# A change to a kernel

A Trainium2 kernel in raw Bass. Each change is traced through the code before it is run; then its result is given, and at the end why.

## The inputs

From the reference program:

~~~python
D_MODEL = 2048
BATCH = 1
SEQ = 256
DEPTH = 2
DEC_BATCH = 8
DEC_SEQ = 4
PAST_LEN = 2048
PAGE_SIZE = 128
EXPAND = 2
D_INNER = EXPAND * D_MODEL
N_AB = (DEPTH + 1) // 2
N_C = DEPTH // 2
CHUNK = 64
EPS = 1e-6
GLA_WIDTH = D_INNER // 2
GLA_HEADS = 4
GLA_DK = GLA_WIDTH // 2 // GLA_HEADS
GLA_DV = GLA_WIDTH // GLA_HEADS
GLA_QK = GLA_HEADS * GLA_DK
GLA_LOWRANK = 16
GLA_GATE_TEMP = 16.0
ML_WIDTH = D_INNER // 2
ML_HEADS = 4
ML_DK = ML_WIDTH // 2 // ML_HEADS
ML_DV = ML_WIDTH // ML_HEADS
ML_QK = ML_HEADS * ML_DK
ML_CONV = 4
AB_SPLITS = (GLA_QK, GLA_QK, GLA_WIDTH, GLA_WIDTH, GLA_LOWRANK,
             ML_QK, ML_QK, ML_WIDTH, ML_WIDTH, ML_WIDTH, ML_HEADS, ML_HEADS)
AB_IN = 2 * GLA_QK + 2 * GLA_WIDTH + GLA_LOWRANK + 2 * ML_QK + 3 * ML_WIDTH + 2 * ML_HEADS
SSD_HEAD_DIM = 64
SSD_HEADS = D_INNER // SSD_HEAD_DIM
SSD_GROUPS = 8
SSD_HPG = SSD_HEADS // SSD_GROUPS
SSD_STATE = 128
SSD_CONV = 4
SSD_CONV_DIM = D_INNER + 2 * SSD_GROUPS * SSD_STATE
~~~

The reference program's inputs, by name, type and shape:

~~~text
x_prompt: float32 [1, 256, 2048]
x_sample: float32 [8, 4, 2048]
state_gla: float32 [1, 8, 4, 256, 512]
state_mlstm_c: float32 [1, 8, 4, 256, 512]
state_mlstm_n: float32 [1, 8, 4, 256]
state_mlstm_m: float32 [1, 8, 4]
state_mlstm_conv: float32 [1, 8, 3, 2048]
state_ssm: float32 [1, 8, 64, 64, 128]
state_ssm_conv: float32 [1, 8, 3, 6144]
norm_ab: float32 [1, 2048]
w_in_ab: float32 [1, 2048, 14360]
gla_w_a2: float32 [1, 16, 1024]
gla_b_a: float32 [1, 1024]
gla_norm: float32 [1, 2048]
mlstm_conv_w: float32 [1, 4, 2048]
mlstm_conv_b: float32 [1, 2048]
mlstm_b_i: float32 [1, 4]
mlstm_b_f: float32 [1, 4]
mlstm_norm: float32 [1, 2048]
w_out_ab: float32 [1, 4096, 2048]
norm_c: float32 [1, 2048]
w_in_c: float32 [1, 2048, 10304]
ssd_conv_w: float32 [1, 4, 6144]
ssd_conv_b: float32 [1, 6144]
ssd_dt_bias: float32 [1, 64]
ssd_a_log: float32 [1, 64]
ssd_d: float32 [1, 64]
ssd_norm: float32 [1, 4096]
w_out_c: float32 [1, 4096, 2048]
final_norm: float32 [2048]
~~~

## The kernel

This version passes the check below. Parts that the changes do not touch are left out, as marked.

~~~python
from contextlib import ExitStack
import concourse.bass as bass
import numpy as np
from concourse import mybir
from concourse.alu_op_type import AluOpType as ALU
F32 = mybir.dt.float32
F32R = mybir.dt.float32r
U32 = mybir.dt.uint32
ACT = mybir.ActivationFunctionType
P = 128
D = 2048
TP, NB, TD = 256, 8, 4
TS = NB * TD
PAIR = 2 * TD
T = TP + TS
S0 = TP
KT = D // P
HD = 4
DK, DV = 256, 512
GW = 256
UK = 4
UNITS = 4
RAW = 4
EPS = 1e-6
CH = 64
SSD_H, SSD_P, SSD_N, SSD_G = 64, 64, 128, 8
CT = 48
C_NAB, C_NC, C_FN, C_GN, C_MN, C_BA, C_MCB = 0, 16, 32, 48, 64, 80, 88
C_MCW, C_SN, C_D = 128, 192, 224
C_SCW, C_SCB = 256, 512
def scw_col(tap):
    return C_SCW + (tap // 2) * 128 + (tap % 2) * CT
class Steps:
    def __init__(self, eng, sem):
        self.eng, self.sem, self.n = eng, sem, 0
    def then_wait(self, ins):
        ins.then_inc(self.sem, 1)
        self.n += 1
        self.eng.wait_ge(self.sem, self.n)
    def restart(self):
        self.eng.sem_clear(self.sem)
        self.n = 0
class Core:
    def __init__(self, nc, ctx):
        self.nc, self.ctx = nc, ctx
        sb, ps = self.sb, self.ps
        self.xn_hi = sb("xn_hi", [P, KT, T], F32R)
        self.xn_lo = sb("xn_lo", [P, KT, T], F32R)
        self.w_raw = sb("w_raw", [P, RAW, UK, GW])
        self.w_hi = sb("w_hi", [P, UNITS, UK, GW], F32R)
        self.w_lo = sb("w_lo", [P, UNITS, UK, GW], F32R)
# ... lines 52 to 56 left out
        self.pmask, self.pseg, self.pair = sb("placed_mask", [P, TS]), sb("placed_seg", [P, NB]), sb("pair_of_batch", [P, 2])
        self.fold = sb("fold", [P, TS])
        self.keep = sb("keep", [P, T])
        self.parT = sb("parT", [P, 640])
        self.bank = [ps(f"bank{i}", [P, 512]) for i in range(8)]
    def sb(self, name, shape, dt=F32, ctx=None):
        return (ctx or self.ctx).enter_context(self.nc.sbuf_tensor(name, shape, dt))
    def ps(self, name, shape):
# ... lines 65 to 75 stand in the diff
    act.activation(core.w_hi[:, j], core.w_raw[:, j % RAW], ACT.Copy).then_inc(ws["hi"], 1)
def split_lo_unit(dve, core, ws, quad, j):
    dve.wait_ge(ws["hi"], quad * UNITS + (j + 1))
    dve.tensor_tensor(core.w_lo[:, j], core.w_raw[:, j % RAW], core.w_hi[:, j].bitcast(F32),
                      ALU.subtract).then_inc(ws["split"], 1)
def project_unit(pe, core, ws, quad, j, hi, lo, kt0, banks, first, last):
    pe.wait_ge(ws["split"], quad * UNITS + (j + 1 + RAW))
    for m in range(2):
        for kk in range(UK):
            k = kt0 + UK * j + kk
            col = slice(P * m, P * m + P)
            f = first and j == 0 and kk == 0
            e = last and j == UNITS - 1 and kk == UK - 1
            pe.matmul(banks[m][:, 0:T], core.w_hi[:, j, kk, col], hi[:, k], start=f, stop=False)
# ... lines 90 to 95 stand in the diff
def split_lo(dve, core, ws, quad):
    for j in range(UNITS):
        split_lo_unit(dve, core, ws, quad, j)
def rsqrt_act(act, out, var, steps):
    steps.then_wait(act.activation(out, var, ACT.Ln))
    return act.activation(out, out, ACT.Exp, scale=-0.5)
def rsqrt_newton(dve, r, var, tmp, steps):
    steps.then_wait(dve.tensor_tensor(tmp, r, r, ALU.mult))
    steps.then_wait(dve.scalar_tensor_tensor(tmp, tmp, -0.5, var, ALU.mult, ALU.mult))
    return dve.scalar_tensor_tensor(r, tmp, 1.5, r, ALU.add, ALU.mult)
def samples(ap, width=TD):
    return ap.rearrange("p (b t) -> p b t", t=width)
def samples2(ap, width=TD):
    return ap.rearrange("p k (b t) -> p k b t", t=width)
class NormJob:
    def __init__(self, core, sem, tag, xT, wcol, sq, var, r, tmp, y=None):
        self.core, self.xT, self.wcol, self.y = core, xT, wcol, y
        self.sq, self.var, self.r, self.tmp = sq, var, r, tmp
        self.ready, self.squared, self.scaled, self.high, self.var_ok, self.r0, self.done, self.sq_free, self.total = (
            sem(f"{tag}_{n}") for n in "x_ready squared scaled high variance r_first normed sq_free total".split())
        self.root = sem(f"{tag}_root")
        self.stored = [sem(f"{tag}_x_stored{q}") for q in range(KT // 4)]
    def store(self, sp, dst, q):
        sp.wait_ge(self.ready, 4 * q + 4)
        sp.dma_start(dst[:, 4 * q:4 * q + 4], self.xT[:, 4 * q:4 * q + 4]).then_inc(self.stored[q], 16)
# ... lines 121 to 139 left out
    def vector_columns(self, dve, bank, steps):
        var, r = self.var[:, 0:6], self.r[:, 0:6]
        dve.wait_ge(self.total, 1)
        dve.tensor_scalar(var, bank[:, 0:6], 1.0 / D, EPS, ALU.mult, ALU.add).then_inc(self.var_ok, 1)
        dve.wait_ge(self.r0, 1)
        rsqrt_newton(dve, r, var, self.var[:, 16:22], steps).then_inc(self.root, 1)
# ... lines 146 to 148 left out
    def tensor_total(self, pe, bank):
        pe.wait_ge(self.sq_free, KT)
        pe.matmul(bank[:, 0:T], self.core.ones[:], self.tmp[:], start=True, stop=True).then_inc(self.total, 1)
    def scalar_r(self, act, steps, then=None):
        act.wait_ge(self.var_ok, 1)
        rsqrt_act(act, self.r[:], self.var[:], steps).then_inc(self.r0, 1)
        if then is not None:
            then()
        if self.y is None:
            for i in range(0, KT, 4):
                act.wait_ge(self.scaled, i // 4 + 1)
                act.activation(self.core.xn_hi[:, i:i + 4], self.xT[:, i:i + 4], ACT.Copy).then_inc(self.high, 1)
    def vector(self, dve, bank, steps, between=None):
# ... lines 162 to 182 left out
    def rest(self, dve, k):
        c = self.core
        dve.wait_ge(self.high, k // 4 + 1)
        dve.tensor_tensor(c.xn_lo[:, k:k + 4], self.xT[:, k:k + 4], c.xn_hi[:, k:k + 4].bitcast(F32), ALU.subtract
                          ).then_inc(self.done, 1)
def gate_product(pe, core, hi, lo, out, normed, done):
    for k in range(KT):
        if k % 4 == 0:
            pe.wait_ge(normed, k // 4 + 1)
        pe.matmul(out, hi[:, k], core.xn_hi[:, k], start=k == 0, stop=False)
        pe.matmul(out, hi[:, k], core.xn_lo[:, k], start=False, stop=False)
        ins = pe.matmul(out, lo[:, k], core.xn_hi[:, k], start=False, stop=k == KT - 1)
    ins.then_inc(done, 1)
def gate_weights(core, ctx):
    return [core.sb("gate_" + n, [P, KT, 96], d, ctx) for n, d in (("w", F32), ("w_hi", F32R), ("w_lo", F32R))]
def raw_high(act, core, xT, wcol, k):
    return act.activation(core.xn_hi[:, k], xT[:, k], ACT.Copy, scale=core.parT[:, wcol + k:wcol + k + 1])
def raw_low(dve, core, xT, wcol, k):
    return dve.scalar_tensor_tensor(core.xn_lo[:, k], xT[:, k], core.parT[:, wcol + k:wcol + k + 1],
                                    core.xn_hi[:, k].bitcast(F32), ALU.mult, ALU.subtract)
RAWQ = 2
def setup(nc, core, io, scr, ws, gw, first, r):
    with ExitStack() as tmp:
        sb = lambda n, s, d=F32: core.sb(n, s, d, tmp)
        sem = lambda n: nc.alloc_semaphore(name="su_" + n)
        xr = sb("x_rows", [P, 3, D])
        xT = sb("su_xT", [P, KT, T])
        par = sb("par_rows", [P, 5, P])
# ... lines 211 to 213 left out
        sq, var, t1 = sb("su_sq", [P, KT, T]), sb("su_var", [P, T]), sb("su_t", [P, T])
        x_in = [sem(f"x_in{q}") for q in range(4)]
        stored = [sem(f"x_stored{q}") for q in range(4)]
# ... lines 217 to 221 left out
        B = core.bank
# ... lines 223 to 239 left out
        def _(sp):
# ... lines 241 to 251 left out
            for quad in range(2, RAWQ + 2):
                for j in range(UNITS):
                    c0 = 2048 + (quad - 2) * GW if quad < 4 else 4096
# ... lines 255 to 307 left out
            dve.sem_inc(ws["split"], RAW)
# ... lines 309 to 353 left out
            act.sem_inc(ws["used"], UNITS)
# ... lines 355 to 399 left out
        def _(pe):
# ... lines 401 to 414 left out
            def total(half):
# ... lines 416 to 447 left out
    return dict(hist=sb("ml_history", [P, 16, 24]),
                acol=sb("ml_a_cols", [P, 3, 4]), dcol=sb("ml_decay_cols", [NB, 4]),
                nrow=sb("ml_n_rows", [NB, 4 * DK]), nT=sb("ml_nT", [P, 8, NB]), front=sb("proj_front", [P, 4, T]), root=sb("first_root", [P, T]))
# ... lines 451 to 453 left out
        self.core, self.io, self.out, self.scr, self.g = core, io, out, scr, g
# ... lines 455 to 476 left out
        out, scr, m = self.out, self.scr, self.m
# ... lines 478 to 485 left out
    def scalar(self, act, at, st):
        if at == (2, 0):
            act.wait_ge(self.fu_d, 1)
            st.then_wait(act.activation(self.fa[:], self.fr[:], ACT.Abs))
            st.then_wait(act.activation(self.fa[:], self.fa[:], ACT.Exp, scale=-1.0))
            act.activation(self.fa[:], self.fa[:], ACT.Ln, bias=1.0).then_inc(self.fl_d, 1)
        if at == (3, 0):
            act.wait_ge(self.u_d, 8)
            st.then_wait(act.activation(self.au[:], self.mn[:], ACT.Abs))
        if at == (3, 1):
            st.then_wait(act.activation(self.au[:], self.au[:], ACT.Exp, scale=-1.0))
            act.wait_ge(self.rows_d, 1)
            act.activation(self.dex[:], self.R[:, R_DEC:R_N], ACT.Exp).then_inc(self.dx_d, 1)
        if at == (3, 2):
            act.activation(self.au[:], self.au[:], ACT.Ln, bias=1.0).then_inc(self.sp_d, 1)
    def tensor(self, pe, at):
        core, B = self.core, self.core.bank
# ... lines 503 to 524 left out
        core, g, B = self.core, self.g, self.core.bank
# ... lines 526 to 576 left out
            dve.tensor_copy(g["hist"][:].rearrange("p t c -> p (t c)"), B[5][:, 0:384])
# ... lines 578 to 587 left out
def ab_mixers(nc, core, io, out, scr, g, ws):
    with ExitStack() as tmp:
        sb = lambda n, s, d=F32: core.sb(n, s, d, tmp)
        sem = lambda n: nc.alloc_semaphore(name="ab_" + n)
# ... lines 592 to 610 left out
        CP = 3 + TP + NB * 7
# ... lines 612 to 614 left out
        var, r, t1 = (sb(n, [P, T]) for n in ("var", "r", "t1"))
# ... lines 616 to 632 left out
        gw = sb("out_dt_w", [P, KT, 64])
        cqf = cq[:].rearrange("p m c -> p (m c)")
        op.place([cqf[:, c:c + 2 * T].rearrange("p (m t) -> p m t", t=T) for c in (0, 2 * T)] + [Ek[:], kf[:]], *bufs[:2])
        rest = OutRest(nc, core, sem, io, out, scr, op, gw, *bufs[2:], None)
        block = tmp.enter_context(nc.Block())
        B = core.bank
# ... lines 639 to 647 left out
        def turns(eng, written_out=False):
# ... lines 649 to 663 left out
        def load_head(sp, ml, h, q0, first=0):
# ... lines 665 to 1019 left out
            act.sem_inc(s["proj_free"], 4)
# ... lines 1021 to 1067 left out
        def v_gla_factors(dve, h, st):
# ... lines 1069 to 1071 left out
            prod = lambda c0, n, x: dve.tensor_tensor(DD[:, :, c0:c0 + n], DD[:, :, c0:c0 + n], x, ALU.mult)
# ... lines 1073 to 1098 left out
                    dve.tensor_copy(hv, g["hist"][:, bass.ds(h * 2 + (8 * k + m), 1), :].rearrange("p o (b t) -> p (o b) t", t=3))
# ... lines 1100 to 1157 left out
        def v_part(dve, slot, ml, h, H, st):
            if slot == 0:
# ... lines 1160 to 1176 left out
                c0 = C_MN if ml else C_GN
# ... lines 1178 to 1204 left out
                dve.tensor_scalar(var[:], B[6][:, 0:T], 1.0 / DV, EPS, ALU.mult, ALU.add).then_inc(s["var_ok"], 1)
# ... lines 1206 to 1297 left out
Q_OUT_AB, Q_SSD, Q_OUT_C = 56, 72, 112
OG = D // GW
class OutProj:
    def __init__(self, core, sem, io, scr, ws, last, par0):
        self.core, self.ws, self.last, self.par0 = core, ws, last, par0
        self.q0 = Q_OUT_C if last else Q_OUT_AB
        self.w = io["w_out_c" if last else "w_out_ab"][0].rearrange("(k p) c -> p k c", p=P)
        self.scr, self.x_src = scr, scr["x1T" if last else "x0T"]
        self.o_in = [sem(f"out_o_in{c}") for c in range(8)]
        self.o_high, self.o_split = sem("out_o_high"), sem("out_o_split")
        self.x_in = [sem(f"out_x_in{i}") for i in range(4)]
# ... lines 1309 to 1314 left out
        half, og = (n // OG, n % OG) if isinstance(n, int) else (1, n - OG)
        k = KT * half + UK * j
        load_unit(sp, self.core, self.ws, n + self.q0, j, self.w[:, k:k + UK, bass.ds(og * GW, GW)])
    def chunk(self, c):
        hi, lo = (self.core.xn_hi, self.core.xn_lo) if c < 4 else (self.o2_hi, self.o2_lo)
# ... lines 1320 to 1323 left out
    def high_o(self, act, c):
        hi, lo = self.chunk(c)
        act.wait_ge(self.o_in[c], 16)
        act.activation(hi, lo.bitcast(F32), ACT.Copy).then_inc(self.o_high, 1)
    def low_o(self, dve, c):
        hi, lo = self.chunk(c)
        dve.wait_ge(self.o_high, c + 1)
        dve.tensor_tensor(lo, lo.bitcast(F32), hi.bitcast(F32), ALU.subtract).then_inc(self.o_split, 1)
    def load_x(self, sp, og):
        if og >= 4:
            sp.wait_ge(self.x_out[og % 4], 16)
        sp.dma_start(self.slots[og % 4], self.x_src[:, 2 * og:2 * og + 2]).then_inc(self.x_in[og % 4], 16)
    def store_x(self, sp, og):
        sp.wait_ge(self.summed, og + 1)
        sp.dma_start(self.scr["xhT"][:, 2 * og:2 * og + 2], self.slots[og % 4]).then_inc(self.x_out[og % 4], 16)
    def project(self, pe, n, j):
        c = self.core
        hi, lo = (c.xn_hi, c.xn_lo) if isinstance(n, int) and n < OG else (self.o2_hi, self.o2_lo)
        if isinstance(n, int) and n % OG == 0:
            pe.wait_ge(self.o_split, j + 4 * (n // OG) + 1)
        par = (n + self.par0) % 2 if isinstance(n, int) else None
        project_unit(pe, c, self.ws, n + self.q0, j, hi, lo, 0, self.pairs[par], True, True)
    def add_half(self, dve, og):
        dve.wait_ge(self.ws["used"], (self.q0 + og + 2) * UNITS)
        dve.wait_ge(self.x_in[og % 4], 16 * (og // 4 + 1))
        x, pair = self.slots[og % 4], self.pairs[(og + self.par0) % 2]
# ... lines 1350 to 1355 stand in the diff
        self.last, self.q0, self.xT, self.sq = op.last, op.q0 + OG, xT, sq
# ... lines 1357 to 1366 stand in the diff
    def sync(self, sp):
        op, norm, io, out = self.op, self.norm, self.io, self.out
        for j in range(UNITS):
            op.load_weights(sp, OG + 1, j)
        op.store_x(sp, OG - 1)
# ... lines 1372 to 1374 left out
        if self.last:
            for f in range(4):
                for j in range(3):
                    n = 3 * f + j
                    sp.wait_ge(self.y_rows[n % 2], n // 2 + 1)
                    if j < 2:
                        sp.dma_start(out["y_p"][0, j * P:(j + 1) * P, f * 512:(f + 1) * 512], self.rows[:, n % self.RS]
                                     ).then_inc(self.saved[n % self.RS], 16)
                    else:
                        sp.dma_start(out["y_s"].rearrange("b t c -> (b t) c")[:, f * 512:(f + 1) * 512], self.rows[0:TS, n % self.RS]
                                     ).then_inc(self.saved[n % self.RS], 16)
            for i in range(self.RS):
                sp.wait_ge(self.saved[i], 16 * 12 // self.RS)
        else:
# ... lines 1389 to 1397 stand in the diff
        pool.dma_start(self.xT[:], self.scr["xhT"]).then_inc(self.x_in, 16)
        if self.gw is not None:
            pool.dma_start(self.gw[:], self.io["w_in_c"][0].rearrange("(k p) c -> p k c", p=P)[:, :, 10240:10304]).then_inc(self.gw_in, 16)
            pool.wait_ge(self.gw_in, 16)
    def t_group(self, pe, og, par):
        op = self.op
        if isinstance(og, int) and og < 2:
            pe.wait_ge(op.summed, OG - 1 + og)
        else:
            pe.wait_ge(self.norm.ready, og * 2 - 2)
        for j in range(UNITS):
            if isinstance(og, int) and og == 0:
                pe.wait_ge(op.o_split, 4 + j + 1)
            project_unit(pe, self.core, op.ws, og + self.q0, j, op.o2_hi, op.o2_lo, 0, op.pairs[(par + op.par0) % 2], True, True)
    def tensor(self, pe):
        core, norm = self.core, self.norm
        B = core.bank
        self.t_group(pe, 0, 0)
        self.t_group(pe, 1, 1)
        if self.last:
            for og in range(2, OG):
                self.t_group(pe, og, og % 2)
                if 4 <= og < OG - 1:
                    self.t_rows(pe, og - 4, 0, 4)
            self.t_rows(pe, 3, 0, 2)
# ... lines 1423 to 1434 stand in the diff
            n = 3 * f + j
            w_ = P if j < 2 else TS
# ... lines 1437 to 1443 left out
    def raw_rows(self, act, f):
        for j in range(3):
# ... lines 1446 to 1448 left out
            act.activation(self.rows[0:k, n], self.core.bank[5 + j][0:k, :], ACT.Copy).then_inc(self.raw, 1)
# ... lines 1450 to 1454 left out
    def rows_out(self, eng, scaled, n):
        k = P if n % 3 < 2 else TS
        if n < 9:
            eng.wait_ge(self.raw, n + 1)
            src = self.rows[0:k, n]
        else:
            eng.wait_ge(self.turned, n + 1)
            src = self.core.bank[5 + n % 3][0:k, :]
        scaled(self.rows[0:k, n], src, self.norm.r[0:k, 2 * (n % 3):2 * (n % 3) + 1]).then_inc(self.y_rows[n % 2], 1)
    def a_squares(self, act, tiles, n):
        norm = self.norm
        for i in range(2):
            if not (isinstance(n, int) and n < 4):
                act.wait_ge(norm.sq_free, n + i - 3)
            act.wait_ge(norm.ready, n + i + 1)
            slot = (n + i) % 4 if isinstance(n, int) else tiles[1] + i
            act.activation(self.sq[:, slot:slot + 1], self.xT[:, bass.ds(n + i, 1)], ACT.Square).then_inc(norm.squared, 1)
    def scalar(self, act):
        core, ws, q0, norm = self.core, self.op.ws, self.q0, self.norm
        st = Steps(act, self.act_s)
        if self.last:
            for og in range(OG):
                if og < OG - 1:
                    split_hi(act, core, ws, q0 + og + 1)
                self.a_squares(act, None, 2 * og)
                self.a_weigh(act, 2 * og)
                if 4 <= og < OG - 1:
                    self.raw_rows(act, og - 4)
            norm.scalar_columns(act, st)
            act.wait_ge(norm.root, 1)
# ... lines 1485 to 1504 stand in the diff
        for m in range(2):
            x = self.xT[:, bass.ds(og * 2 + m, 1)].rearrange("p o t -> p (o t)")
            dve.tensor_tensor(x, op.pairs[(par + op.par0) % 2][m][:, 0:T], x, ALU.add).then_inc(norm.ready, 1)
    def v_sums(self, dve, n, slot):
        for i in range(2):
            self.norm.vector_sum(dve, n + i, slot + i)
# ... lines 1511 to 1516 stand in the diff
                dve.wait_ge(self.x_in, 16)
            if og:
                self.v_sums(dve, 0, 0)
            self.v_group(dve, og, og)
        with dve.Fori(1, OG // 2 - 1) as pr:
            for par in range(2):
                split_lo(dve, core, ws, pr * 2 + (q0 + par + 1))
# ... lines 1524 to 1545 stand in the diff
    if skip:
        sb("skip", [P, skip // 4])
    xT, sq = sb("xT", [P, KT, T]), sb("sq", [P, 4, T])
    var, r, t1 = (sb(n, [P, T]) for n in ("var", "r", "t1"))
    return o2_hi, o2_lo, xT, sq, var, r, t1, (sb("rows", [P, 12, 512]) if last else None)
K_C0, K_C1, K_CS, K_C01, K_D0, K_D1, K_DS, K_W0, K_W1, K_ES, K_N = range(11)
def layer1_buffers(core, ctx):
    return dict(hist=core.sb("ssd_history", [P, CT, 24], F32, ctx), cols=core.sb("ssd_cols", [P, K_N, SSD_H], F32, ctx))
class Gates1:
    def __init__(self, core, sem, io, scr, g, ctx, gap):
        self.core, self.io, self.scr, self.g = core, io, scr, g
        sb = lambda n, s, d=F32: core.sb("g1_" + n, s, d, ctx)
        self.crow, self.par = sb("conv_rows", [24, 6144]), sb("params", [64, 8])
# ... lines 1559 to 1577 left out
    def scalar(self, act, k, st):
        if k == 0:
            act.wait_ge(self.s_in, 32)
            act.activation(self.par[:, 1:2], self.par[:, 1:2], ACT.Exp)
            act.wait_ge(self.u_d, 1)
            st.then_wait(act.activation(self.au[:], self.dt[:], ACT.Abs))
            st.then_wait(act.activation(self.au[:], self.au[:], ACT.Exp, scale=-1.0))
            act.activation(self.au[:], self.au[:], ACT.Ln, bias=1.0).then_inc(self.sp_d, 1)
        if k == 2:
            act.wait_ge(self.wx_d, 1)
            act.activation(self.wx[:], self.wx[:], ACT.Exp)
            act.activation(self.we[:, TS:2 * TS], self.we[:, TS:2 * TS], ACT.Exp).then_inc(self.wx_e, 1)
    def tensor(self, pe, k):
        core, B = self.core, self.core.bank
        if k == 3:
            pe.wait_ge(self.r_in, 16)
            for t in range(CT):
                i = pe.transpose(B[5 + t // 16][:, 24 * (t % 16):24 * (t % 16) + 24], self.crow[:, t * P:(t + 1) * P],
                                 core.ident[0:24, 0:24])
            i.then_inc(self.turned, 1)
        if k == 5:
            pe.wait_ge(self.pad_d, 1)
            pe.wait_ge(self.hist, 1)
            for n in range(K_N):
# ... lines 1602 to 1618 stand in the diff
            st.then_wait(dve.tensor_scalar(c[:], dt[:], par[:, 1:2], None, ALU.mult))
            st.then_wait(dve.tensor_tensor_scan(c[:], keep2[:], c[:], 0.0, ALU.mult, ALU.add))
            dve.tensor_scalar(au[:], c[:], -1.0, None, ALU.mult).then_inc(self.nc_d, 1)
            dve.tensor_scalar(we[:, TS:2 * TS], c[:, S0:T], -1.0, None, ALU.mult)
            st.then_wait(dve.tensor_tensor(tot[:, 0:1], c[:, P - 1:P], c[:, TP - 1:TP], ALU.add))
# ... lines 1624 to 1642 left out
                ins = dve.tensor_copy(g["hist"][:, 16 * i:16 * i + 16].rearrange("p t c -> p (t c)"), B[5 + i][:, 0:384])
# ... lines 1644 to 1648 left out
def ssd_mixer(nc, core, io, out, scr, g, ws):
    with ExitStack() as tmp:
        sb = lambda n, s, d=F32: core.sb("ssd_" + n, s, d, tmp)
        sem = lambda n: nc.alloc_semaphore(name="ssd_" + n)
        CP = 3 + TP + NB * 7
# ... lines 1654 to 1667 left out
        xp, cy, cth = (sb(n, [P, 6, CP]) for n in ("conv_in", "conv_out", "conv_tanh"))
# ... lines 1669 to 1675 left out
        var, r, t1 = (sb(n, [P, T]) for n in ("var", "r", "t1"))
        pst = sb("prompt_state", [P, 4, P])
        tail = sb("tail", [P, 6, 27])
        tailr = stT[:].rearrange("p s c -> p (s c)")[0:27, 0:768]
        cw, cc, wn, dd = sb("conv_w", [P, 6, 5]), sb("cols_cur", [P, K_N, 8]), sb("norm_w", [P, 4]), sb("d_cur", [P, 4])
# ... lines 1681 to 1687 stand in the diff
        tmp.close()
        with ExitStack() as over:
            g1 = Gates1(core, sem, io, scr, g, over, ahead)
        op = OutProj(core, sem, io, scr, ws, True, 1)
# ... lines 1692 to 1694 left out
        rest = OutRest(nc, core, sem, io, out, scr, op, None, *bufs[2:], rows)
        block = tmp.enter_context(nc.Block())
        B = core.bank
        pairs = [(B[0], B[1]), (B[2], B[3])]
        wv = io["w_in_c"][0].rearrange("(k p) c -> p k c", p=P)
        NG, SL = SSD_G, 5
# ... lines 1701 to 1721 left out
            b, n = at(job, G)
            eng.wait_ge(full[b], n + 1)
            return B[4 + b]
# ... lines 1725 to 1730 stand in the diff
                for gg in range(1, NG):
                    yield gg, gg - 1
            else:
                with eng.Fori(1, NG - 1) as gg:
                    yield gg, gg - 1
                yield NG - 1, NG - 2
# ... lines 1737 to 1753 stand in the diff
        @block.sync
        def _(sp):
            g1.sync(sp)
# ... lines 1757 to 1759 left out
            for n in range(OG + 1):
                for j in range(UNITS):
                    if n == 1:
                        sp.wait_ge(ws["used"], Q_OUT_C * UNITS + (j + 1))
# ... lines 1764 to 1961 left out
        def t_out(pe, G):
            t_step(pe, 0, G)
            for i in range(OG):
                if i < 2:
                    pe.wait_ge(s["proj_free"], NG * SL + i - 1)
# ... lines 1967 to 1972 left out
            rest.tensor(pe)
        @block.tensor
        def _(pe):
            for gg, G in turns(pe, True):
# ... lines 1977 to 1986 stand in the diff
                            t_step(pe, 0, G)
                        if gg is not None and i == 0 and j == 0 and G is not None:
# ... lines 1989 to 1996 stand in the diff
                            t_step(pe, 4 * i + j, G)
        def left_over(gg, k):
            return isinstance(gg, int) and gg == NG - 1 and k == 19
        def a_evac(act, gg, i):
# ... lines 2001 to 2006 stand in the diff
                bk = pairs[i % 2][m]
                if i < 3:
                    act.activation(xp[:, 2 * i + m, 3:3 + TP], bk[:, 0:TP], ACT.Copy)
                    ins = act.activation(samples(xp[:, 2 * i + m, 3 + TP:], 7)[:, :, 3:7], samples(bk[:, S0:T]), ACT.Copy)
                else:
                    ins = act.activation(z[:, 2 * i - 6 + m], bk[:, 0:T], ACT.Copy)
            ins.then_inc(s["proj_free"], 1)
        def a_step(act, k, G, st):
            if k == 1:
                bk = wait_full(act, "stack", G)
                act.activation(xw3[:], bk[0:96, :], ACT.Copy)
                act.activation(xsr[96:128], bk[96:128, :], ACT.Copy).then_inc(free[at("stack", 0)[0]], 1)
            if k == 2:
                bk = wait_full(act, "brow", G)
                act.activation(brow[:].rearrange("p j n -> p (j n)"), bk[:, 0:256], ACT.Copy).then_inc(s["brow"], 1)
# ... lines 2022 to 2084 left out
        def _(act):
            st = Steps(act, s["act"])
            for gg, G in turns(act):
                st.restart()
# ... lines 2089 to 2104 stand in the diff
                            a_step(act, 4 * i + j, G, st)
                        if gg is not None:
                            a_prep(act, 4 * i + j, gg, st)
        def v_prep(dve, k, gg, st):
            parts = ((slice(0, 4), gg * 4, 4), (slice(4, 5), gg + 32, 1), (slice(5, 6), gg + 40, 1))
            if k == 8:
                dve.wait_ge(s["conv_in_used"], gg + 1)
                for t, t0, n in parts:
                    hv = samples2(xp[:, t, 3 + TP:], 7)[:, :, :, 0:3]
                    dve.tensor_copy(hv, samples2(g["hist"][:, bass.ds(t0, n), :], 3))
                    for tap in range(5):
                        c0 = scw_col(tap) if tap < 4 else C_SCB
# ... lines 2117 to 2137 left out
            if k == 17:
# ... lines 2139 to 2149 left out
                hi = stack[:].bitcast(F32R)
# ... lines 2151 to 2255 left out
        def v_out(dve, G, st):
# ... lines 2257 to 2262 left out
            for i in range(OG):
                for j in range(UNITS):
# ... lines 2265 to 2267 left out
                    if i == OG - 1:
                        op.low_o(dve, 4 + j)
                op.add_half(dve, i)
            rest.vector(dve)
# ... lines 2272 to 2296 stand in the diff
                                dve.memset(xsr[0:96], 0.0)
# ... lines 2298 to 2304 stand in the diff
        core = Core(nc, ctx)
        scr = {n: nc.dram_tensor(f"scr_{n}", s, F32).ap() for n, s in
               (("x0T", [P, KT, T]), ("x1T", [P, KT, T]), ("xhT", [P, KT, T]), ("oT", [P, 32, T]), ("gcum", [P, 8, T]), ("ml_rows", [4, R_N]),
                ("negc", [SSD_H, T]), ("we", [SSD_H, 2 * TS]))}
        ws = weight_sems(lambda n: ctx.enter_context(nc.semaphore(n)), "all")
        with ExitStack() as layer:
            g = layer0_buffers(core, layer)
            with ExitStack() as early:
                gw = gate_weights(core, early)
# ... lines 2314 to 2330 left out
def kernel(**inputs):
# ... lines 2332 to 2335 left out
    for name in _INS:
        a = np.ascontiguousarray(inputs[name])
        arrays[f"in_{name}"] = a
        io[name] = nc.dram_tensor(f"in_{name}", a.shape, mybir.dt.from_np(a.dtype), kind="ExternalInput").ap()
# ... lines 2340 to 2343 left out
~~~

## The check

Each version is built for the chip and then run in the instruction-level simulator with its race detector on. The run must end, and the outputs must be finite and agree with the reference within bounds. A version can fail by a data race, a semaphore race, a deadlock, NaN or inf, wrong values, a read of memory that it has not written, or a refusal by the build. The simulator fills memory that was never written with NaN and refuses most reads of bytes that still belong to an earlier tile.

## Change 1, to the kernel above

~~~diff
--- before.py
+++ after.py
@@ -65,11 +65,19 @@
         return self.ctx.enter_context(self.nc.psum_tensor(name, shape, F32))
 def weight_sems(sem, tag):
     return dict(arrived=[sem(f"{tag}_w_arrived{j}") for j in range(RAW)], hi=sem(f"{tag}_w_hi"),
-                split=sem(f"{tag}_w_split"), used=sem(f"{tag}_w_used"), turns=sem(f"{tag}_w_turns"))
+                split=sem(f"{tag}_w_split"), used=sem(f"{tag}_w_used"), turns=sem(f"{tag}_w_turns"),
+                pair=[sem(f"{tag}_w_pair{j}") for j in range(RAW)])
 def load_unit(sp, core, ws, quad, j, src):
     sp.wait_ge(ws["split"], quad * UNITS + (j + 1))
     sp.sem_inc(ws["turns"], 1)
     sp.dma_start(core.w_raw[:, j % RAW], src).then_inc(ws["arrived"][j % RAW], 16)
+def load_pair_unit(sp, core, ws, quad, j, srcs):
+    sp.wait_ge(ws["split"], quad * UNITS + (j + 1))
+    sp.sem_inc(ws["turns"], 1)
+    for t, arrived in ((0, ws["pair"][j % RAW]), (1, ws["arrived"][j % RAW])):
+        sp.dma_start(core.w_raw[:, j % RAW, :, t * P:(t + 1) * P], srcs[t]).then_inc(arrived, 16)
+def pair_arrived(act, ws, gg, j):
+    act.wait_ge(ws["pair"][j % RAW], gg * (16 * UNITS // RAW) + 16 * (j // RAW + 1))
 def split_hi_unit(act, core, ws, quad, j):
     act.wait_ge(ws["arrived"][j % RAW], quad * (16 * UNITS // RAW) + 16 * (j // RAW + 1))
     act.wait_ge(ws["used"], quad * UNITS + (j + 1))
@@ -90,6 +98,30 @@
             pe.matmul(banks[m][:, 0:T], core.w_hi[:, j, kk, col], lo[:, k], start=False, stop=False)
             ins = pe.matmul(banks[m][:, 0:T], core.w_lo[:, j, kk, col], hi[:, k], start=False, stop=e)
     ins.then_inc(ws["used"], 1)
+def project_last(pe, core, ws, quad, hi, lo, banks, tile_used):
+    j = UNITS - 1
+    pe.wait_ge(ws["split"], quad * UNITS + (j + 1 + RAW))
+    for kk in range(UK):
+        k = UK * j + kk
+        for m in range(2):
+            col = slice(P * m, P * m + P)
+            pe.matmul(banks[m][:, 0:T], core.w_hi[:, j, kk, col], hi[:, k], start=False, stop=False)
+            pe.matmul(banks[m][:, 0:T], core.w_hi[:, j, kk, col], lo[:, k], start=False, stop=False)
+            ins = pe.matmul(banks[m][:, 0:T], core.w_lo[:, j, kk, col], hi[:, k], start=False, stop=kk == UK - 1)
+        ins.then_inc(tile_used if kk < UK - 1 else ws["used"], 1)
+def swap_high_last(act, core, ws, quad, xT, tile_used, high):
+    for kk in range(UK):
+        k = KT - UK + kk
+        if kk < UK - 1:
+            act.wait_ge(tile_used, kk + 1)
+        else:
+            act.wait_ge(ws["used"], (quad + 2) * UNITS)
+        act.activation(core.xn_hi[:, k], xT[:, k], ACT.Copy).then_inc(high, 1)
+def swap_low_last(dve, core, xT, high, normed):
+    for kk in range(UK):
+        k = KT - UK + kk
+        dve.wait_ge(high, UNITS + kk)
+        dve.tensor_tensor(core.xn_lo[:, k], xT[:, k], core.xn_hi[:, k].bitcast(F32), ALU.subtract).then_inc(normed, 1)
 def split_hi(act, core, ws, quad):
     for j in range(UNITS):
         split_hi_unit(act, core, ws, quad, j)
@@ -1350,6 +1382,8 @@
         for m in range(2):
             ins = dve.tensor_tensor(x[:, m], pair[m][:, 0:T], x[:, m], ALU.add)
         ins.then_inc(self.summed, 1)
+def raw_banks(core):
+    return [(core.bank[6], core.bank[7]), (core.bank[2], core.bank[3])]
 class OutRest:
     def __init__(self, nc, core, sem, io, out, scr, op, gw, xT, sq, var, r, t1, rows):
         self.nc, self.core, self.io, self.out, self.scr, self.op, self.gw = nc, core, io, out, scr, op, gw
@@ -1357,10 +1391,11 @@
         self.rows = rows
         self.RS = 12
         self.weighed, self.raw = sem("rest_weighed"), sem("rest_raw_rows")
-        self.saved = [sem(f"rest_saved{i}") for i in range(self.RS)]
+        self.saved = [sem(f"rest_saved{i}") for i in range(self.RS)] if self.last else []
         self.x_in, self.dve_s, self.act_s, self.turned = (sem("rest_" + n) for n in "x_in dve act turned".split())
         self.y_rows = [sem("rest_y_rows_vector"), sem("rest_y_rows_scalar")]
         self.gw_in, self.gw_hi, self.gw_lo, self.prod = (sem("rest_" + n) for n in "gate_w_in gate_w_hi gate_w_lo product".split())
+        self.raw_hi, self.raw_lo, self.tile_used = (sem("rest_" + n) for n in "raw_high raw_low tile_used".split())
         self.wh, self.wl = (x[:].rearrange("p k t -> p (k t)")[:, 0:KT * 64].rearrange("p (k c) -> p k c", c=64)
                             for x in (op.o2_hi, op.o2_lo))
         self.norm = NormJob(core, sem, "rest_norm", xT, C_FN if self.last else C_NC, sq, var, r, t1, xT if self.last else None)
@@ -1389,9 +1424,14 @@
             for q in range(3):
                 norm.store(sp, self.scr["x1T"], q)
             wc = io["w_in_c"][0].rearrange("(k p) c -> p k c", p=P)
+            for i in range(2):
+                for j in range(UNITS):
+                    c0 = 4096 + GW * i
+                    load_unit(sp, self.core, op.ws, Q_SSD + i, j, wc[:, UK * j:UK * j + UK, c0:c0 + GW])
+            norm.store(sp, self.scr["x1T"], 3)
             for j in range(UNITS):
-                load_unit(sp, self.core, op.ws, Q_SSD, j, wc[:, UK * j:UK * j + UK, 4096:4096 + GW])
-            norm.store(sp, self.scr["x1T"], 3)
+                k = slice(UK * j, UK * j + UK)
+                load_pair_unit(sp, self.core, op.ws, Q_SSD + 2, j, [wc[:, k, c0:c0 + P] for c0 in (8192, 9216)])
     def gpsimd(self, pool):
         for i in range(4):
             pool.wait_ge(self.op.x_out[i], 32)
@@ -1423,12 +1463,21 @@
             norm.tensor_columns(pe, B[4])
             self.t_rows(pe, 3, 2, 4)
         else:
-            with pe.Fori(1, OG // 2) as pr:
-                self.t_group(pe, pr * 2, 0)
-                self.t_group(pe, pr * 2 + 1, 1)
-            norm.tensor_total(pe, B[4])
+            for og in range(2, OG):
+                self.t_group(pe, og, og % 2)
+            for j in range(UNITS):
+                self.t_raw(pe, 0, j)
+                if j == 1:
+                    norm.tensor_total(pe, B[5])
             pe.wait_ge(self.gw_lo, 1)
-            gate_product(pe, core, self.wh, self.wl, B[4][0:64, 0:T], norm.done, self.prod)
+            gate_product(pe, core, self.wh, self.wl, B[4][0:64, 0:T], self.raw_lo, self.prod)
+            for j in range(UNITS - 1):
+                self.t_raw(pe, 1, j)
+            project_last(pe, core, self.op.ws, Q_SSD + 1, core.xn_hi, core.xn_lo, raw_banks(core)[1], self.tile_used)
+    def t_raw(self, pe, n, j):
+        core = self.core
+        pe.wait_ge(self.raw_lo, UK * j + UK)
+        project_unit(pe, core, self.op.ws, Q_SSD + n, j, core.xn_hi, core.xn_lo, 0, raw_banks(core)[n], True, True)
     def t_rows(self, pe, f, m0, m1):
         core = self.core
         for j in range(3):
@@ -1485,20 +1534,30 @@
             for n in range(1, 12, 2):
                 self.rows_out(act, lambda o, i, r: act.activation(o, i, ACT.Copy, scale=r), n)
             return
-        for og in range(2):
+        for og in range(OG):
             split_hi(act, core, ws, q0 + og + 1)
+            for k in (2 * og, 2 * og + 1):
+                act.wait_ge(norm.ready, k + 1)
+                raw_high(act, core, self.xT, C_NC, k).then_inc(self.raw_hi, 1)
             self.a_squares(act, None, 2 * og)
-        with act.Fori(1, OG // 2 - 1) as pr:
-            for par in range(2):
-                split_hi(act, core, ws, pr * 2 + (q0 + par + 1))
-                self.a_squares(act, (None, 2 * par), pr * 4 + 2 * par)
-        for og in (OG - 2, OG - 1):
-            split_hi(act, core, ws, q0 + og + 1)
-            self.a_squares(act, None, 2 * og)
+        quad = Q_SSD + 1
         act.wait_ge(self.gw_in, 16)
         act.wait_ge(ws["used"], (q0 + OG + 1) * UNITS)
         act.activation(self.wh, self.gw[:], ACT.Copy).then_inc(self.gw_hi, 1)
-        norm.scalar_r(act, st)
+        split_hi_unit(act, core, ws, quad, 0)
+        split_hi_unit(act, core, ws, quad, 1)
+        act.wait_ge(norm.var_ok, 1)
+        rsqrt_act(act, norm.r[:], norm.var[:], st).then_inc(norm.r0, 1)
+        split_hi_unit(act, core, ws, quad, 2)
+        split_hi_unit(act, core, ws, quad, 3)
+        for c in range(UNITS - 1):
+            act.wait_ge(norm.scaled, c + 1)
+            act.wait_ge(ws["used"], (quad + 1) * UNITS + c + 1)
+            act.activation(core.xn_hi[:, 4 * c:4 * c + 4], self.xT[:, 4 * c:4 * c + 4], ACT.Copy).then_inc(norm.high, 1)
+            pair_arrived(act, ws, 0, c)
+            split_hi_unit(act, core, ws, quad + 1, c)
+        act.wait_ge(norm.scaled, UNITS)
+        swap_high_last(act, core, ws, quad, self.xT, self.tile_used, norm.high)
     def v_group(self, dve, og, par):
         op, norm = self.op, self.norm
         dve.wait_ge(op.ws["used"], og * UNITS + (self.q0 + 2) * UNITS)
@@ -1511,6 +1570,12 @@
     def vector(self, dve):
         core, ws, q0, norm = self.core, self.op.ws, self.q0, self.norm
         st = Steps(dve, self.dve_s)
+        if self.last:
+            self.v_last(dve, st)
+        else:
+            self.v_first(dve, st)
+    def v_last(self, dve, st):
+        core, ws, q0, norm = self.core, self.op.ws, self.q0, self.norm
         for og in range(2):
             split_lo(dve, core, ws, q0 + og + 1)
             if og == 0:
@@ -1524,22 +1589,56 @@
                 self.v_sums(dve, pr * 4 + (2 * par - 2), 2 - 2 * par)
                 self.v_group(dve, pr * 2 + par, par)
         for og in (OG - 2, OG - 1):
-            if not (self.last and og == OG - 1):
+            if og < OG - 1:
                 split_lo(dve, core, ws, q0 + og + 1)
             self.v_sums(dve, 2 * og - 2, 2 - 2 * (og % 2))
             self.v_group(dve, og, og % 2)
         self.v_sums(dve, KT - 2, 2)
-        if self.last:
-            norm.vector_columns(dve, core.bank[4], st)
-            dve.wait_ge(norm.root, 1)
-            for n in range(0, 12, 2):
-                self.rows_out(dve, lambda o, i, r: dve.tensor_scalar(o, i, r, None, ALU.mult), n)
-            return
-        def gate_low():
-            dve.wait_ge(self.gw_hi, 1)
-            dve.tensor_tensor(self.wl, self.gw[:], self.wh.bitcast(F32), ALU.subtract).then_inc(self.gw_lo, 1)
-        norm.vector(dve, core.bank[4], st, gate_low)
-        dve.wait_ge(norm.done, KT // 4)
+        norm.vector_columns(dve, core.bank[4], st)
+        dve.wait_ge(norm.root, 1)
+        for n in range(0, 12, 2):
+            self.rows_out(dve, lambda o, i, r: dve.tensor_scalar(o, i, r, None, ALU.mult), n)
+    def v_raw(self, dve, og):
+        for k in (2 * og, 2 * og + 1):
+            dve.wait_ge(self.raw_hi, k + 1)
+            raw_low(dve, self.core, self.xT, C_NC, k).then_inc(self.raw_lo, 1)
+    def v_first(self, dve, st):
+        core, ws, q0, norm = self.core, self.op.ws, self.q0, self.norm
+        for og in range(OG):
+            for j in range(UNITS - 1 if og == OG - 1 else UNITS):
+                split_lo_unit(dve, core, ws, q0 + og + 1, j)
+            if og == 0:
+                dve.wait_ge(self.x_in, 16)
+            else:
+                self.v_sums(dve, 2 * og - 2, 2 - 2 * (og % 2))
+                self.v_raw(dve, og - 1)
+            self.v_group(dve, og, og % 2)
+        split_lo_unit(dve, core, ws, Q_SSD, UNITS - 1)
+        self.v_raw(dve, OG - 1)
+        self.v_sums(dve, KT - 2, 2)
+        dve.wait_ge(self.gw_hi, 1)
+        dve.tensor_tensor(self.wl, self.gw[:], self.wh.bitcast(F32), ALU.subtract).then_inc(self.gw_lo, 1)
+        quad = Q_SSD + 1
+        split_lo_unit(dve, core, ws, quad, 0)
+        split_lo_unit(dve, core, ws, quad, 1)
+        dve.wait_ge(norm.total, 1)
+        dve.tensor_scalar(norm.var[:], core.bank[5][:, 0:T], 1.0 / D, EPS, ALU.mult, ALU.add).then_inc(norm.var_ok, 1)
+        dve.wait_ge(norm.r0, 1)
+        st.then_wait(rsqrt_newton(dve, norm.r[:], norm.var[:], norm.tmp[:], st))
+        dve.tensor_copy(core.bank[5][:, 0:T], norm.r[:])
+        split_lo_unit(dve, core, ws, quad, 2)
+        split_lo_unit(dve, core, ws, quad, 3)
+        for c in range(UNITS):
+            dve.wait_ge(norm.stored[c], 16)
+            for k in range(4 * c, 4 * c + 4):
+                w = core.parT[:, C_NC + k:C_NC + k + 1]
+                ins = dve.scalar_tensor_tensor(self.xT[:, k], self.xT[:, k], w, norm.r[:], ALU.mult, ALU.mult)
+            ins.then_inc(norm.scaled, 1)
+        for c in range(UNITS - 1):
+            norm.rest(dve, 4 * c)
+            split_lo_unit(dve, core, ws, quad + 1, c)
+        swap_low_last(dve, core, self.xT, norm.high, norm.done)
+        dve.wait_ge(norm.done, UNITS - 1 + UK)
 def rest_buffers(core, tag, ctx, last, skip):
     sb = lambda n, s, d=F32: core.sb(f"{tag}_{n}", s, d, ctx)
     o2_hi, o2_lo = sb("o_hi", [P, KT, T], F32R), sb("o_lo", [P, KT, T], F32R)
@@ -1602,17 +1701,18 @@
                 i = pe.transpose(B[5 + n // 8][:, 64 * (n % 8):64 * (n % 8) + 64], self.pad[:, n * P:(n + 1) * P],
                                  core.ident[0:64, 0:64])
             i.then_inc(self.turned, 1)
-    def vector(self, dve, k, st):
+    def vector(self, dve, k, st, root=None):
         core, g, B = self.core, self.g, self.core.bank
         par, dt, au, c, keep2, wx = self.par, self.dt, self.au, self.c, self.keep2, self.wx
         pad, we, tot = self.pad, self.we, self.tot
         cs = samples(c[:, S0:T])
         if k is None:
+            st.then_wait(dve.tensor_tensor(dt[:], B[4][0:64, 0:T], root[0:64], ALU.mult))
+            dve.wait_ge(self.s_in, 32)
+            dve.tensor_scalar(dt[:], dt[:], par[:, 0:1], None, ALU.add).then_inc(self.u_d, 1)
             dve.memset(pad[:], 0.0)
             st.then_wait(dve.tensor_copy(keep2[:], core.keep[0:64]))
             dve.memset(keep2[:, P:P + 1], 0.0)
-            dve.wait_ge(self.s_in, 32)
-            dve.tensor_scalar(dt[:], B[4][0:64, 0:T], par[:, 0:1], None, ALU.add).then_inc(self.u_d, 1)
         if k == 1:
             dve.wait_ge(self.sp_d, 1)
             st.then_wait(dve.scalar_tensor_tensor(dt[:], dt[:], 0.0, au[:], ALU.max, ALU.add))
@@ -1681,7 +1781,6 @@
         s = {n: sem(n) for n in ("proj_free conv_in_used conv tanh prep stacks nb_in args exps decays we_in we_used "
                                  "st_used brow xsd tanh_z zg gated squared o_ready o_stored r_first pst_out pst_stored "
                                  "tails tail_out upd dve act pool_w decayed sq_sum").split()}
-        b_arrived = [sem(f"b_arrived{j}") for j in range(RAW)]
         full = [sem(f"bank{4 + i}_full") for i in range(4)]
         free = [sem(f"bank{4 + i}_free") for i in range(4)]
         st_in, st_out = [sem(f"state_in{i}") for i in range(2)], [sem(f"state_out{i}") for i in range(2)]
@@ -1725,6 +1824,7 @@
         def fill(job):
             return B[4 + at(job, 0)[0]], full[at(job, 0)[0]]
         TAIL_STEPS = (14, 16)
+        TURN_1 = {9: 3, 12: 5}
         def turns(eng, written_out=False):
             yield 0, None
             if written_out:
@@ -1737,17 +1837,14 @@
             yield None, NG - 1
         def load_group(sp, gg):
             for i in range(SL):
-                if isinstance(gg, int) and gg == 0 and i == 0:
+                if isinstance(gg, int) and gg == 0 and i < 3:
                     continue
                 for j in range(UNITS):
                     k = slice(UK * j, UK * j + UK)
                     quad = gg * SL + (Q_SSD + i)
                     if i == 2:
                         srcs = [wv[:, k, bass.ds(gg * P + (8192 + 1024 * t), P)] for t in range(2)]
-                        sp.wait_ge(ws["split"], quad * UNITS + (j + 1))
-                        sp.sem_inc(ws["turns"], 1)
-                        for t, arrived in ((0, b_arrived[j % RAW]), (1, ws["arrived"][j % RAW])):
-                            sp.dma_start(core.w_raw[:, j % RAW, :, t * P:(t + 1) * P], srcs[t]).then_inc(arrived, 16)
+                        load_pair_unit(sp, core, ws, quad, j, srcs)
                     else:
                         c0 = (4096, 4096 + GW, None, 0, GW)[i]
                         load_unit(sp, core, ws, quad, j, wv[:, k, bass.ds(gg * 512 + c0, GW)])
@@ -1977,10 +2074,10 @@
                 if gg is None:
                     t_out(pe, G)
                     continue
-                for i in range(SL):
+                for i in range(2 if G is None else 0, SL):
                     if gg is not None:
                         n = gg * SL + (i - 1)
-                        if i > 1 or (i == 1 and G is not None):
+                        if i > 2 or (i > 0 and G is not None):
                             pe.wait_ge(s["proj_free"], n)
                     for j in range(UNITS):
                         if G is not None and i == 0 and j == 0:
@@ -1989,8 +2086,10 @@
                             pe.wait_ge(s["proj_free"], gg * SL)
                         if gg is not None:
                             project_unit(pe, core, ws, gg * SL + (Q_SSD + i), j, core.xn_hi, core.xn_lo, 0, pairs[i % 2], True, True)
-                            if G is None:
-                                g1.tensor(pe, 4 * i + j)
+                            if G is None and 4 * i + j in TURN_1:
+                                if 4 * i + j == 9:
+                                    pe.wait_ge(s["proj_free"], 1)
+                                g1.tensor(pe, TURN_1[4 * i + j])
                             if 4 * i + j in TAIL_STEPS:
                                 t_tail(pe, TAIL_STEPS.index(4 * i + j), gg)
                         if G is not None and i + j > 0:
@@ -2001,6 +2100,8 @@
             act.wait_ge(ws["used"], gg * (SL * UNITS) + (Q_SSD + i + 2) * UNITS)
             if i == 0:
                 act.wait_ge(s["conv_in_used"], gg + 1)
+            if i == 2 and isinstance(gg, int) and gg == 0:
+                act.wait_ge(s["proj_free"], 2)
             if i == 3:
                 act.wait_ge(s["zg"], gg)
             for m in range(2):
@@ -2089,16 +2190,20 @@
                 if gg is None:
                     a_out(act, G, st)
                     continue
-                for i in range(SL):
+                if G is None:
+                    pair_arrived(act, ws, 0, UNITS - 1)
+                    split_hi_unit(act, core, ws, Q_SSD + 2, UNITS - 1)
+                    g1.scalar(act, 0, st)
+                for i in range(2 if G is None else 0, SL):
                     for j in range(UNITS):
                         if G is not None and i == 0 and j == 0:
                             a_step(act, 0, G, st)
                         if gg is not None:
                             if i == 1:
-                                act.wait_ge(b_arrived[j % RAW], gg * (16 * UNITS // RAW) + 16 * (j // RAW + 1))
+                                pair_arrived(act, ws, gg, j)
                             split_hi_unit(act, core, ws, gg * SL + (Q_SSD + i + 1), j)
-                            if G is None:
-                                g1.scalar(act, 4 * i + j, st)
+                            if G is None and 4 * i + j == 9:
+                                g1.scalar(act, 2, st)
                             if j == UNITS - 1:
                                 a_evac(act, gg, i)
                         if G is not None and i + j > 0 and not left_over(gg, 4 * i + j):
@@ -2272,25 +2377,37 @@
         @block.vector
         def _(dve):
             st = Steps(dve, s["dve"])
+            st.then_wait(dve.tensor_copy(r[:], B[5][:, 0:T]))
+            g1.vector(dve, None, st, r)
+            split_lo_unit(dve, core, ws, Q_SSD + 2, UNITS - 1)
+            for i in range(2):
+                for m in range(2):
+                    bk = raw_banks(core)[i][m]
+                    dve.tensor_tensor(xp[:, 2 * i + m, 3:3 + TP], bk[:, 0:TP], r[:, 0:TP], ALU.mult)
+                    ins = dve.tensor_tensor(samples(xp[:, 2 * i + m, 3 + TP:], 7)[:, :, 3:7], samples(bk[:, S0:T]),
+                                            samples(r[:, S0:T]), ALU.mult)
+                ins.then_inc(s["proj_free"], 1)
             dve.memset(cwide[:], 0.0)
             st.then_wait(dve.memset(xp[:, :, 0:3], 0.0))
             dve.sem_inc(s["conv_in_used"], 1)
             for gg, G in turns(dve):
-                st.restart()
+                if G is not None:
+                    st.restart()
                 if gg is None:
                     v_out(dve, G, st)
                     continue
-                if G is None:
-                    g1.vector(dve, None, st)
-                for i in range(SL):
+                for i in range(2 if G is None else 0, SL):
                     for j in range(UNITS):
                         if G is not None and i == 0 and j == 0:
                             v_step(dve, 0, G, st)
+                        if G is None and (i, j) == (2, 0):
+                            g1.vector(dve, 1, st)
                         if gg is not None:
                             split_lo_unit(dve, core, ws, gg * SL + (Q_SSD + i + 1), j)
                         if G is None:
-                            g1.vector(dve, 4 * i + j, st)
-                            if 4 * i + j == 6:
+                            for k in {9: (2, 3), 10: (4,), 13: (6,)}.get(4 * i + j, ()):
+                                g1.vector(dve, k, st)
+                            if 4 * i + j == 13:
                                 dve.wait_ge(g1.done, 1)
                                 dve.memset(cbm[0:96, 384:416], 0.0)
                                 dve.memset(PP[0:96, :, 384:416], 0.0)
@@ -2298,7 +2415,10 @@
                         if G is not None and i + j > 0 and not left_over(gg, 4 * i + j):
                             v_step(dve, 4 * i + j, G, st)
                         if gg is not None:
-                            v_prep(dve, 4 * i + j, gg, st)
+                            if G is None and 4 * i + j == 11:
+                                v_prep(dve, 8, gg, st)
+                            if G is not None or 4 * i + j > 11:
+                                v_prep(dve, 4 * i + j, gg, st)
 def program(nc, io, out):
     with ExitStack() as ctx:
         ctx.enter_context(nc.allow_non_contiguous_dma(reason="a few columns of gates"))
~~~

### Trace

1. The diff, in order.
 - `weight_sems` adds `pair[0..3]`; `load_pair_unit` and `pair_arrived` are new.
 - `project_last`, `swap_high_last` and `swap_low_last` touch `xn_hi/xn_lo` tiles 12..15 and `tile_used`, `used`, `high`, `done`.
 - `raw_banks` names banks (6,7) and (2,3). `saved` becomes empty when not last; `raw_hi`, `raw_lo`, `tile_used` are added.
 - `OutRest.sync` loads quads 72, 73 and 74. `tensor` runs quads 72 and 73 on raw x, with the total in B[5] and gates in B[4].
 - `scalar` and `vector` are unrolled, with a raw split, a rescale and a swap.
 - `Gates1.vector(None)` multiplies B[4] by `root`.
 - `ssd_mixer` starts group 0 at i=2, copies B[5] to `r`, scales the raw banks into `xp`, and moves the g1 steps to 8..13.

2. Weight counters. `split` starts with RAW=4 and `used` with 4. After quad q, unit j, both read 4(q+1)+j+1.
 - Out quads are 64..71. Act runs `split_hi(q0+og+1)` for 65..72, then 73 units 0..3, then 74 units 0..2. Unit (74,3) comes at the ssd start and 75 from i=2.
 - Vector does 65..71 whole, 72 units 0..2, (72,3), 73, and 74 units 0..2, then (74,3) in ssd.
 - Sync loads 72, 73, 74, and `i < 3: continue` skips them later. No unit is doubled or lost.

3. Can sync block? Stores 0..2 wait `ready` up to 12, given by `v_group(5)`. Load (73,3) waits split (72,3), which Vector issues after `v_group(7)`. Store 3 then waits ready 16, already given. Pair load (74,j) waits split (73,j). Vector waits `stored[3]` only after split (73,3), and store 3 stands before the pair loads. No cycle.

4. Out groups.
 - For og=0, act runs `split_hi(65)`, waits ready 1 and 2, writes xn_hi 0 and 1, then squares. Vector at og=1 splits 66, sums 0 and 1 from slot 0, and does `raw_low` 0 and 1 on raw_hi 1 and 2.
 - For og=2 the slot is 2; for og=7 n=12, slot 0; the last sum is n=14, slot 2. All equal n%4.
 - PE group 7 waits ready 12, meaning group 5's pair has been read.
 - Does `raw_high` overwrite an operand in use? First-half quads 56..63 read xn_hi, but ready 1 follows quad 64. The skill's TensorE page says MATMULs complete in program order, so those reads are over.

5. The middle. PE: (72,0) on raw_lo 4, (72,1) on 8, total on sq_free 16, (72,2), (72,3), gates, then 73.
 - Act: (73,0) needs used (72,0) and (73,1) needs (72,1), then it waits `var_ok`.
 - Vector: gate low, split (73,0) and (73,1), then total, var_ok and r0. PE reaches the total without (73,·), so nothing circles.
 - `wh` overwrites `o2_hi` after `used` reaches (64+9)*4=292, which is quad 71 finished.

6. The swap. For c=0 act waits scaled 1 and used 74*4+1, meaning (73,0) done; gates and 72 precede it on PE.
 - c=2 waits used 299. Tiles 12..14 wait `tile_used` 1..3; `project_last` increments those after both columns m. Tile 15 waits used (73+2)*4=300.
 - `high` goes 1..3, then 4..7. Vector waits c+1, then `UNITS + kk` = 4..7. `done` ends at 3+4=7, as awaited.
 - `start=True` for banks 2,3 is in (73,0), so `start=False` in `project_last` accumulates.

7. In-place scaling of xT: raw_high is over by raw_hi 16, the squares by the sums, the stores by `stored[c]`. The unscaled x reaches x1T.

8. B[5]: PE writes the total and Vector reads it after `total`. Vector then writes r as fp32, legal in PSUM. `then_wait` stands before that copy. The ssd block first reads B[5] into its own `r`, waits, and only then uses it. g1.tensor(3) writes B[5..7] after `proj_free` 1, incremented after banks 6,7 are read; the copy of B[5] is earlier on Vector. Ordered.

9. Operands: `dve.tensor_tensor(xp..., bk, r, mult)` has one PSUM and one SBUF input, and `dt = B[4][0:64] * root[0:64]` likewise. The VectorE limit of one PSUM tensor input holds. The dt product is awaited before the bias add.

10. `proj_free` in group 0: Vector gives 1 and 2, act gives 3, 4, 5. `a_evac` i=2 waits 2 first, so threshold 2 is never met by act. PE i=3 waits 2 before writing B[2], B[3]; i=4 waits 3 before B[0], B[1]. Group 1, i=1 waits 5. Counts agree.

11. `pair`: one 16 per unit in OutRest, then group gg waits 16gg+16 at i==1. Group 0 is awaited in OutRest for units 0..2 and at the ssd start for unit 3. Agrees.

12. g1 order. Act splits (74,3), then scalar(0) waits u_d, which Vector gives before its own split (74,3). Vector takes sp_d at (2,0).
 - Step 9: act 2 takes wx from Vector 1, which ran at (2,0), then Vector 3. PE transposes at 9, Vector copies hist at 10, PE turns columns at 12, Vector reads at 13. Each consumer follows its producer.
 - `v_prep(8)` moves to 11, after hist at 10 is written.

13. Do later steps overtake Vector step 13? PE step 14 needs split (75,2), made at Vector step 10, so PE can reach `t_tail` before Vector has read the columns from B[5], B[6]. Whether `t_tail` waits on something later, and which bank it takes, is in left-out lines. Likewise act writes `z` at step 15, possibly before `g1.done`; whether z, or the early-written `r`, lies under g1's overlay depends on `ahead`, also left out. No printed line makes either a fault.

14. Skipped `v_prep` 0..7 and 9..11 in group 0: the printed branches are k==8 and k==17; the rest is left out. Semaphores shrink overall (12 `saved` gone from the first OutRest, three added per OutRest, `b_arrived` replaced by `pair`). No SBUF is added.

15. Every printed counter closes. The riskiest new access is the overwrite of xn_hi tiles 12..15 while PE still projects; `act.wait_ge(tile_used, kk + 1)` and the final wait on `used` 300 close it. The remaining risk is overlay or bank reuse around steps 13 to 15, which would be a data race. The forecast is a pass.

Verdict before the run: it passes the check (chance of passing: 68 in 100).

### Result

The version failed with a data race.

~~~text
RaceCondition: Single-core race (core 0)
READ(ssd_history) without proper synchronization with prior op WRITE(ssd_history) which is DVE instruction #1298, but this READ is only synchronized with DVE instructions through #1286.
Prior Instruction I-22489 : DVE TensorCopy wait:S[ssd_g1_turned]>=1 out=[dt.float32@ssd_history_set:[[1152, 128], [1, 384]]] in=[dt.float32@bank5_set:[[512, 128], [1, 384]]] 
Current Instruction I-22495 : DVE TensorCopy wait:S[ssd_conv_in_used]>=1 out=[dt.float32@ssd_conv_in_set+259:[[1890, 128], [315, 4], [7, 8], [1, 3]]] in=[dt.float32@ssd_history_set:[[1152, 128], [1, 96]]] 
~~~

## Trying a fix

The message sets DVE #1298, the copy of `bank5` into `ssd_history`, against a later DVE copy from `ssd_history` into `ssd_conv_in`; the reader is synchronized only through #1286. The writer is `g1.vector(dve, 4, st)`, now run at step 10. The reader is `hv` in `v_prep(dve, 8, gg, st)`, now run at step 11. Before, steps 4 and 8 held them, with `split_lo_unit` calls between: a wait on `hi` reaches Vector's split one quad earlier through `used`. At step 11 that split is the one of step 7, too early. The line `if G is None and 4 * i + j == 11:` set it off. Program order is no wait for completed data, so Vector must wait for its history copies. `tensor` waits `self.hist` before overwriting their banks, so that semaphore likely marks the last copy.

~~~diff
--- before.py
+++ after.py
@@ -2417,4 +2417,5 @@
                         if gg is not None:
                             if G is None and 4 * i + j == 11:
+                                dve.wait_ge(g1.hist, 1)
                                 v_prep(dve, 8, gg, st)
                             if G is not None or 4 * i + j > 11:
~~~

If `g1.hist` is raised by the last of the three history copies, the wait covers all of them, #1298 included, before `v_prep(8)` reads any slice. The copies stand earlier on Vector, so the wait cannot circle, and it changes no count or space. The main risk is a hidden second fault: the late `v_prep(8)` also leaves less distance to the convolution steps, and the bank and overlay use around steps 13 to 15 rests on left-out lines. Chance of passing: 69 in 100.

The patched version passed the check.

The run confirms that the wait closes the race, and it bears out the guess at the left-out increment; no chip was run. It cures the fault, and only group 0 waits. One reading is false. "that split is the one of step 7": group 0 starts at i=2, and unit (74,3) is split before the loop. The account of the old kernel is also incomplete: by way of PE's wait on `split`, step 8 reaches only step 4's split, before the copy. The same `hi` wait did cover the copy, because the `used` count behind it comes after PE's wait on `hist` at step 5.

## Why change 1 failed

A wait on another engine's semaphore proves a Vector write complete only when that engine's increment comes after it has waited for the write, directly or through another engine. Queue order on Vector alone does not count for the checker, whose message says how far this READ is synchronized.

In the old kernel `dve.wait_ge(g1.done, 1)` at step 6 proved the history copy complete, and the `hi` waits of the splits at steps 6 to 8 did so too, since PE raises `used` for them after step 5. PE passes `pe.wait_ge(self.hist, 1)` before the transposes of `g1.tensor(5)`, and `done` follows them, likely in a left-out line. The change moved `g1.tensor(5)`, with PE's wait on `hist`, to step 12, the wait on `done` to step 13 and the read to step 11, so the PE wait no longer reached Vector in time.

On a chip (not run), the VectorE page measures stale reads between consecutive instructions and says one intervening DVE instruction removes them. The step 11 split always intervenes, so probably only the checker objects, though that measurement covers just a few forms.

The trace in hindsight. Step 12 went wrong: "`v_prep(8)` moves to 11, after hist at 10 is written." It took program order on Vector for completion and named no wait, although producer and consumer share the engine. Its sentence "Each consumer follows its producer" has the same gap.

The diff moves `dve.wait_ge(g1.done, 1)` from step 6 to step 13. Listing what that wait used to cover would have exposed the read at step 11. Step 15's "Every printed counter closes" left this pair unexamined, since a closed counter does not show that a wait stands between the two accesses.

The doubts in step 13, about `t_tail` reusing a bank and about overlays, are not this fault. The patched version leaves those lines unchanged, and its run reported nothing there; a chip was not run.

To carry over. When a change moves a Vector write, a Vector read of the same buffer, or a wait on any engine that linked them, name the semaphore wait or the drain that completes the write before the read; a later position on the Vector queue does not satisfy the checker.
